# A change to a kernel

A Trainium2 kernel in raw Bass. Each change is traced through the code before it is run; then its result is given, and at the end why.

## The inputs

From the reference program:

~~~python
D_MODEL = 1024
BATCH = 1
SEQ = 512
DEPTH = 1
DEC_BATCH = 8
DEC_SEQ = 4
PAST_LEN = 1024
PAGE_SIZE = 128
D_A = D_MODEL // 2
G_A = 4
C_G = D_A // G_A
CHUNK = 128
HEAD_DIM = 64
H_G = 8
GROUPS = ((128, 1), (512, 4), (2048, 16))
N_GROUPS = 3
N_HEADS_B = H_G * N_GROUPS
D_QKV = N_HEADS_B * HEAD_DIM
D_B_OUT = H_G * HEAD_DIM
N_KEYS = 129
SUB_BLOCK = 128
ROT_DIM = HEAD_DIM // 4
ROPE_THETA = 500000.0
D_FF = 4 * D_MODEL
D_PLE = 256
D_IN = 2 * D_A + 3 * D_QKV + 2 * D_MODEL
EPS = 1e-6
NEG = -1e30
kernel_name = "gated_gmlp_dilated_attn_decoder_step"
_drawn_inputs = setup_inputs
def setup_inputs(seed: int = 0) -> dict:
    key = jax.random.key(seed)
    ks = jax.random.split(key, 32)
    f32 = jnp.float32
    def nrm(k, shape, scale=1.0):
        return jax.random.normal(k, shape, f32) * scale
    def gain(k, shape):
        return 1.0 + 0.05 * jax.random.normal(k, shape, f32)
    out = {
        "x_prompt": nrm(ks[0], (BATCH, SEQ, D_MODEL)),
        "x_sample": nrm(ks[1], (DEC_BATCH, DEC_SEQ, D_MODEL)),
        "p_prompt": nrm(ks[2], (DEPTH, BATCH, SEQ, D_PLE)),
        "p_sample": nrm(ks[3], (DEPTH, DEC_BATCH, DEC_SEQ, D_PLE)),
        "cache_kv_w128": nrm(ks[4], (DEPTH, DEC_BATCH, 2, min(GROUPS[0][0], PAST_LEN), H_G, HEAD_DIM)),
        "cache_kv_w512": nrm(ks[5], (DEPTH, DEC_BATCH, 2, min(GROUPS[1][0], PAST_LEN), H_G, HEAD_DIM)),
        "cache_kv_w2048": nrm(ks[6], (DEPTH, DEC_BATCH, 2, min(GROUPS[2][0], PAST_LEN), H_G, HEAD_DIM)),
        "g_mix": gain(ks[7], (DEPTH, D_MODEL)),
        "w_in": nrm(ks[8], (DEPTH, D_MODEL, D_IN), D_MODEL ** -0.5),
        "g_v": gain(ks[9], (DEPTH, D_A)),
        "w_s": nrm(ks[10], (DEPTH, G_A, CHUNK, CHUNK), CHUNK ** -0.5),
        "b_s": 1.0 + 0.1 * nrm(ks[11], (DEPTH, G_A, CHUNK)),
        "g_q": gain(ks[12], (DEPTH, HEAD_DIM)),
        "g_k": gain(ks[13], (DEPTH, HEAD_DIM)),
        "w_oa": nrm(ks[14], (DEPTH, D_A, D_MODEL), D_A ** -0.5),
        "w_ob": nrm(ks[15], (DEPTH, D_B_OUT, D_MODEL), D_B_OUT ** -0.5),
        "w_o": nrm(ks[16], (DEPTH, D_MODEL, D_MODEL), D_MODEL ** -0.5),
        "g_ffn": gain(ks[17], (DEPTH, D_MODEL)),
        "w_ff1": nrm(ks[18], (DEPTH, D_MODEL, D_FF), D_MODEL ** -0.5),
        "w_ff2": nrm(ks[19], (DEPTH, D_FF, D_MODEL), D_FF ** -0.5),
        "g_ple": gain(ks[20], (DEPTH, D_MODEL)),
        "w_ple_gate": nrm(ks[21], (DEPTH, D_MODEL, D_MODEL), D_MODEL ** -0.5),
        "w_ple_proj": nrm(ks[22], (DEPTH, D_PLE, D_MODEL), D_PLE ** -0.5),
    }
    return out
def setup_inputs(seed=0):
    import zlib
    import numpy as np
    out = dict(_drawn_inputs(seed))
    spreads = {}
    factors = {'g_q': 8.0, 'g_ple': 23.658}
    for name, (base, spread) in spreads.items():
        noise = np.random.default_rng([zlib.crc32(name.encode()), seed]).standard_normal(out[name].shape)
        drawn = base * np.exp(spread * noise) if base else spread * noise
        out[name] = __import__('jax').numpy.asarray(drawn.astype(out[name].dtype))
    for name, factor in factors.items():
        out[name] = (out[name] * factor).astype(out[name].dtype)
    return out
~~~

## The kernel

This version passes the check below. Parts that the changes do not touch are left out, as marked.

~~~python
import numpy as np
import concourse.bass as bass
from concourse import mybir
from contextlib import ExitStack
F32, F32R, BF16 = mybir.dt.float32, mybir.dt.float32r, mybir.dt.bfloat16
ALU, ACT, AX = mybir.AluOpType, mybir.ActivationFunctionType, mybir.AxisListType
D, SEQ, NB, T = 1024, 512, 8, 4
NS = NB * T
NT = SEQ + NS
HALF = NT // 2
H, HD, NG = 8, 64, 3
WIN = (128, 512, 1024)
QKV = H * NG * HD
DA, DPLE, DFF = 512, 256, 4096
KD = D // 128
# ... lines 16 to 18 left out
PANELS = []
# ... lines 20 to 26 left out
P_FF = len(PANELS)
NATURAL = ("k", "q", "v", "va")
COLS = {"oa": 512, "ob": 512, "pj": 1024}
UNITS = []
# ... lines 31 to 33 left out
U_FF = len(UNITS)
NFF = 4
FF_PANELS, FF_UNITS = 8, 16
P_PG, U_PG = P_FF + NFF * FF_PANELS, U_FF + NFF * FF_UNITS
STAGED = [k not in ("v", "ga", "gb", "pj") for (_, k, _, _, _) in UNITS]
# ... lines 39 to 45 left out
    return sum(1 for x in range(u + 1) if summed_by_act(x))
def sums_of_dve(u):
    return sum(1 for x in range(u + 1) if UNITS[x][1] in ("k", "q") and not summed_by_act(x))
def sq_count(u):
    return sum(1 for x in range(u + 1) if UNITS[x][1] in SQ_KINDS and not summed_by_act(x))
def root_place(n):
# ... lines 52 to 58 stand in the diff
    return U_FF + 2 * (p - P_FF + 1)
def kqn(u):
    return sum(1 for x in UNITS[:u] if x[1] in ("k", "q"))
def ff_panel(j, q):
    return P_FF + j * FF_PANELS + q
# ... lines 64 to 70 stand in the diff
ALL_PANELS = range(P_PG + 4)
SPLITS, PAIRS = [], []
# ... lines 73 to 76 left out
READY, PANEL_START, PAIR_FREE = {}, {}, {}
# ... lines 78 to 88 left out
        PAIR_FREE[PAIRS[_p]] = PAIR_FREE[PAIRS[_p] + 1] = len(READY)
# ... lines 90 to 103 left out
    uu = (u - U_FF) % FF_UNITS
# ... lines 105 to 116 left out
    _, kind, _, _, sub = UNITS[s]
    return sub == 0 and (kind in NATURAL or kind == "oa" or s == UNIT["u", 0])
def stores_heads(u):
    _, kind, g, _, sub = UNITS[u]
# ... lines 121 to 142 left out
CH_AT = {}
for _n, _s in enumerate(CH_SLOT):
    CH_AT.setdefault(_s, []).append(_n)
CH_FIRST = {(k, g): [c[:2] for c in CHUNKS].index((k, g)) for k in ("keys", "values") for g in range(NG)}
# ... lines 147 to 150 left out
    return sum(1 for c in CHUNKS[:n + 1] if c[0] == CHUNKS[n][0])
# ... lines 152 to 156 left out
TINDEX = {}
# ... lines 158 to 217 left out
STEPS = {s: small_steps(s) for s in range(SLOTS)}
def build(nc, t):
    ctx = ExitStack()
    with ctx:
        base = (nc.sbuf_base + 31) // 32 * 32
        A_H = 0
        A_W = A_H + 2 * KD * NT * 4
        A_C = A_W + 2 * 4096 + 4 * 8192
        A_QK = A_C + 4 * NT * 4
        A_QK1 = A_QK + KD * NT * 4
        A_V = A_QK1 + KD * NT * 4
        A_O = A_V + KD * NT * 4
        OB = 4 * H * 66 * 4
        A_F = A_O + 3 * OB
        A_X = A_O + KD * NT * 4
        A_R = A_F + 4096 + 8192
        A_S = A_R + RING * 4096
        ends = [0]
        def sb(name, shape, dt, at):
            size = int(np.prod(shape[1:])) * (2 if dt == BF16 else 4)
            ends[0] = max(ends[0], at + size)
            return nc.alloc_sbuf_tensor_at(name, shape, dt, offset=base + at)
        h_hi = sb("h_hi", [128, KD, NT], F32R, A_H)
        h_lo = sb("h_lo", [128, KD, NT], F32R, A_H + KD * NT * 4)
# ... lines 242 to 249 left out
        x2_hi = sb("x2_hi", [128, KD, NT], F32R, A_QK)
        x2_lo = sb("x2_lo", [128, KD, NT], F32R, A_V)
# ... lines 252 to 254 left out
        proj = sb("proj", [128, KD, NT], F32, A_QK1)
# ... lines 256 to 270 left out
        rb = sb("rb", [128, NT], F32, A_O + 2 * NT * 4)
        ss = sb("ss", [128, NT], F32, A_O + 3 * NT * 4)
        sqf = sb("sqf", [128, 2, NT], F32, A_O + 4 * NT * 4)
        xT = sb("xT", [128, KD, NT], F32, A_X)
# ... lines 275 to 287 left out
        at = A_S
# ... lines 289 to 295 left out
        A_K = at
# ... lines 297 to 299 left out
        A_T, XB = A_X + KD * NT * 4, 4 * HALF * 4
# ... lines 301 to 304 left out
        xc_hi = [sb(f"xc_hi{x}", [128, 4, HALF], F32R, xc_at[x][0]) for x in range(4)]
        xc_lo = [sb(f"xc_lo{x}", [128, 4, HALF], F32R, xc_at[x][1]) for x in range(4)]
        mixed_part = [sb(f"mixed_part{m}", [128, NT], F32, (A_R + 4 * NT * 4 + 8192, A_S + 8192)[m]) for m in range(2)]
        w_mixed = sb("w_mixed", [128, 2, 1024], F32, A_QK1)
        tc_hi = [sb(f"tc_hi{x}", [128, 4, HALF], F32R, A_QK + x * XB) for x in range(4)]
        tc_lo = [sb(f"tc_lo{x}", [128, 4, HALF], F32R, A_V + x * XB) for x in range(4)]
        wo_one_hi = sb("wo_one_hi", [128, 2, 512], F32R, A_R + 4 * NT * 4)
# ... lines 312 to 317 stand in the diff
        gk_b = sb("gk_b", [128, HD], F32, A_K + 3712)
        gcol = sb("gcol", [128, 3, KD], F32, A_K + 3968)
        mhalf = sb("mhalf", [128, 32], F32, A_K + 4064)
# ... lines 321 to 340 left out
        def sem(name):
            return ctx.enter_context(nc.semaphore(name))
        w_landed = [[sem(f"w_landed{x}{hh}") for hh in range(2)] for x in range(4)]
        w_hi_done, w_lo_done = sem("w_hi_done"), sem("w_lo_done")
        first_hi_done, first_lo_done = sem("first_hi_done"), sem("first_lo_done")
        unit_ready, unit_out, z_used = sem("unit_ready"), sem("unit_out"), sem("z_used")
# ... lines 347 to 377 left out
        w_summed, part_out = sem("w_summed"), sem("part_out")
# ... lines 379 to 384 stand in the diff
            if j is not None:
# ... lines 386 to 428 left out
        def chunk_count(n):
            return sum(16 * len(chunk_loads(x)) for x in range(n % RING, n + 1, RING) if (CHUNKS[x][1] == 2) == (CHUNKS[n][1] == 2))
# ... lines 431 to 436 stand in the diff
                engine.wait_ge(v_stored[g][i], V_STORES[g])
        FIN_STORES = [0, 0, 0]
        for u in range(U_FF):
# ... lines 440 to 465 left out
        def banks(u):
            return (gm[:, 0:2], gm[:, 2:4], psT, psSO)[bank_pair(u)]
        block = ctx.enter_context(nc.Block())
        @block.sync
        def _(sp):
# ... lines 471 to 513 left out
            for s in range(SLOTS):
# ... lines 515 to 561 left out
                if s == 89:
                    sp.wait_ge(t_ready, TINDEX[("sb",)] + 1)
                    sp.dma_start(pn[:], t["p_prompt"].rearrange("(b p) d -> p b d", p=128)).then_inc(p_in, 16)
# ... lines 565 to 570 stand in the diff
                    sp.wait_ge(y_first, 1)
                    sp.dma_start(t["y_prompt"].rearrange("(b p) d -> p b d", p=128)[:, 0:2, cols], xn[:, 0:2, cols]).then_inc(y_stored, 16)
                sp.wait_ge(y_nat, m1)
                sp.dma_start(t["y_sample"][:, cols], xs[:, cols]).then_inc(y_stored, 16)
                if m1 < KD:
                    sp.wait_ge(t_out, TINDEX[("y", m1 - 1)] + 1)
                    sp.dma_start(t["y_prompt"].rearrange("(b p) d -> p b d", p=128)[:, :, cols], xn[:, :, cols]).then_inc(y_stored, 16)
# ... lines 578 to 587 left out
        def _(act):
            steps = [0]
            def link(ins):
                steps[0] += 1
                ins.then_inc(act_step, 1)
                act.wait_ge(act_step, steps[0])
            def split_hi(pp, r, free):
                for hh in range(2):
                    act.wait_ge(w_landed[0][hh], (pp + 1) * 16)
                    if hh == 0 and free is not None:
# ... lines 598 to 604 stand in the diff
                pair_hi(p, hh, 0 if seven(p) else hh)
            def one_hi(p):
                n = SEVENS.index(p)
# ... lines 608 to 610 left out
                if n >= 2:
                    act.wait_ge(unit_ready, READY[SEVENS[n - 2], "p1"])
# ... lines 613 to 616 left out
            def part(p, n):
                first, second = mixed_part if p in MIXED else (sq[:, 0], sq[:, 1])
                bank, dst = ((1, first[:, 0:HALF]), (0, second[:, HALF:NT]), (1, first[:, HALF:NT]), (1, second[:, 0:HALF]))[n]
                act.wait_ge(unit_ready, READY[p, ("p1", "p5", "p6", "p7")[n]])
                x = SEVENS.index(p)
                if x:
                    act.wait_ge(unit_out, first_unit(SEVENS[x - 1]) + 1 + n % 2)
                if x == len(MIXED):
                    act.wait_ge(ss_done, KD)
# ... lines 626 to 635 stand in the diff
                    act.wait_ge(z_used, n - 2)
                    prev = [x for x in range(u) if zc(x) == n - 2 and STAGED[x]][0]
# ... lines 638 to 649 left out
            def evacuate(u):
# ... lines 651 to 658 left out
                def two(ap):
# ... lines 660 to 675 left out
                elif kind == "v":
# ... lines 677 to 686 left out
                    cols = slice(256 * i, 256 * i + 256)
# ... lines 688 to 694 left out
                elif kind in ("ga", "gb"):
# ... lines 696 to 710 left out
                    nc.scalar.activation(two(out), src, ACT.Tanh, scale=0.5).then_inc(unit_out, 1)
                elif kind == "pj":
                    if sub == 0:
# ... lines 714 to 719 stand in the diff
                if kind == "wo":
# ... lines 721 to 745 left out
            def square_x(m, n, zu):
                act.wait_ge(z_used, zu)
                if n >= 2:
                    act.wait_ge(ss_done, n - 1)
                nc.scalar.activation(sq[:, m % 2], xT[:, m], ACT.Square).then_inc(xsq, 1)
# ... lines 751 to 776 left out
            def gained_hi(n, m, zu):
                act.wait_ge(z_used, zu)
                if n == 1 and m == 0:
                    act.wait_ge(w_lo_done, SPLITS[ff_panel(NFF - 1, 5)] + 2)
                nc.scalar.activation(h_hi[:, m], xT[:, m], ACT.Copy, scale=gcol[:, n + 1, m:m + 1]).then_inc(h_hi_done, 1)
# ... lines 782 to 1015 left out
            def take_last():
                m = KD - 1
                n, cols = TINDEX[("y", m)], slice(128 * m, 128 * m + 128)
                act.wait_ge(y_half, 1)
                nc.scalar.copy(xn[:, 0:2, cols], psT[:, n % 2, 0:256].rearrange("p (a n) -> p a n", a=2)).then_inc(y_first, 1)
                act.wait_ge(t_ready, n + 1)
                nc.scalar.copy(xn[:, 2:4, cols], psT[:, (n + 1) % 2, 256:512].rearrange("p (a n) -> p a n", a=2)).then_inc(t_out, 1)
                act.wait_ge(t_out, n + 1)
# ... lines 1024 to 1039 stand in the diff
                    act.wait_ge(unit_ready, READY[U_FF - 1])
                    act.wait_ge(z_used, zc(UNIT["wo", 7]))
                nc.scalar.activation(x_gain[k // 4][:, k % 4], xT[:, k], ACT.Copy, scale=gcol[:, 1, k:k + 1]).then_inc(x_gained, 1)
# ... lines 1043 to 1048 left out
            def hidden_panel(p):
                j, q = divmod(p - P_FF, FF_PANELS)
                new, after = seven(p), seven(p + 1)
# ... lines 1052 to 1059 left out
                if not after:
                    raw_hi(p + 1, 0)
# ... lines 1062 to 1077 stand in the diff
                    else:
                        sums_hi(p + 1, 1, 1)
                        sums_hi(p + 1, 0, 2)
                    return
# ... lines 1082 to 1087 stand in the diff
                        combined_hi(1)
                    if p == P_FF + 1:
                        combined_hi(2 + sub)
                    if after and sub:
                        sums_hi(p + 1, 1, 1)
                    if q < 4:
# ... lines 1094 to 1101 stand in the diff
                if i < 3:
                    raw_hi(P_PG + i + 1, 0)
                    raw_hi(P_PG + i + 1, 1)
                for sub in range(2):
# ... lines 1106 to 1108 left out
                    if m == KD - 1:
                        for half in range(2):
                            act.wait_ge(half_z, half + 1)
                            cols = slice(half * HALF, (half + 1) * HALF)
# ... lines 1113 to 1120 left out
        def _(pe):
# ... lines 1122 to 1207 left out
            def unit(u):
# ... lines 1209 to 1211 left out
                else:
# ... lines 1213 to 1219 left out
                    elif kind in ("oa", "ob"):
                        k0 = 0 if kind == "oa" else 4
# ... lines 1222 to 1231 left out
            def pair_free(u):
# ... lines 1233 to 1235 left out
                elif u < U_FF:
                    pe.wait_ge(unit_out, u - 3)
                elif pair_before(u) is not None:
                    pe.wait_ge(unit_out, pair_before(u) + 1)
# ... lines 1240 to 1246 stand in the diff
                n, u, s = SEVENS.index(p), first_unit(p), PAIRS[p]
                (A, C), (Dd, B) = (banks(u)[:, 0], banks(u)[:, 1]), (banks(u + 1)[:, 0], banks(u + 1)[:, 1])
# ... lines 1249 to 1256 stand in the diff
                pe.wait_ge(w_lo_done, SPLITS[p] + 2)
                pair_free(u)
                product(p, "p2", A, bd[0], x21, True)
# ... lines 1260 to 1273 stand in the diff
                if n >= 2:
# ... lines 1275 to 1484 left out
            def early_and_late(p, early):
                j, u = (p - P_FF) // FF_PANELS, U_FF + 2 * (p - P_FF)
                r = PAIRS[p] // 2 % 2
                for k0, k1 in ((0, early), (early, KD)):
                    for sub in range(2):
                        if k0 == 0:
                            pair_free(u + sub)
                        for k in range(k0, k1):
                            if sub == 0:
                                if k % 4 == 0:
                                    pe.wait_ge(w_lo_done, SPLITS[p] + k // 4 + 1)
                                pe.wait_ge(hid_lo, j * KD + (k + 1))
                            wh, wl = [x[:, r, k * 256 + 128 * sub:k * 256 + 128 * sub + 128] for x in (w_hi, w_lo)]
                            for w, x, first, end in ((wh, x2_hi, k == 0, False), (wh, x2_lo, False, False), (wl, x2_hi, False, k == KD - 1)):
# ... lines 1499 to 1504 stand in the diff
                if seven(p):
# ... lines 1506 to 1513 stand in the diff
                    uu = 2 * q + sub
                    u = U_FF + j * FF_UNITS + uu
# ... lines 1516 to 1538 left out
        def _(dve):
            steps = [0]
            vec = nc.vector
            def link(ins):
                steps[0] += 1
                ins.then_inc(dve_step, 1)
                dve.wait_ge(dve_step, steps[0])
            def split_lo(pp, r):
                for hh in range(2):
                    dve.wait_ge(w_hi_done, pp * 2 + (hh + 1))
                    cols = slice(hh * 1024, hh * 1024 + 1024)
                    vec.tensor_tensor(w_lo[:, r, cols], w_raw[:, hh], w_hi[:, r, cols].bitcast(F32),
                                      ALU.subtract).then_inc(w_lo_done, 1)
            def pair_lo(p, hh, n):
                x = PAIRS[p] + n
                dve.wait_ge(w_hi_done, SPLITS[p] + ((2, 3, 4)[n] if seven(p) else n + 1))
                vec.tensor_tensor(w_pair(w_lo, x).rearrange("p (k n) -> p k n", k=4), raw(p, hh),
                                  w_pair(w_hi, x).rearrange("p (k n) -> p k n", k=4).bitcast(F32), ALU.subtract).then_inc(w_lo_done, 1)
# ... lines 1557 to 1560 left out
            def add_blocks(p, n):
                top, low = [[raw(p, hh)[:, :, 128 * m:128 * m + 128] for m in range(2)] for hh in range(2)]
                out, other = ((low[1], top[1]), (top[1], top[0]), (top[0], low[1]), (low[0], top[0]))[n]
                if n == 0:
                    dve.wait_ge(w_lo_done, SPLITS[p] + 2)
                else:
                    dve.wait_ge(w_summed, 4 * SEVENS.index(p) + n)
                vec.tensor_tensor(out, out, other, ALU.add).then_inc(w_summed, 1)
            def add_parts(p, m):
                u = first_unit(p) + m
                dve.wait_ge(unit_ready, READY[p, ("p3", "p7")[m]])
                dve.wait_ge(part_out, 4 * SEVENS.index(p) + 3 + m)
# ... lines 1573 to 1593 stand in the diff
                dve.wait_ge(unit_out, first_unit(p) + m + 1)
                x = xT[:, 2 * PANELS[p][2] + m]
                vec.tensor_tensor(x, x, z[:, m], (ALU.add, ALU.subtract)[m]).then_inc(z_used, 1)
# ... lines 1597 to 1619 left out
            def combine_mixed(n):
                first, second = slice(0, HALF), slice(HALF, NT)
# ... lines 1622 to 1637 left out
            def combine(n):
                first, second = slice(0, HALF), slice(HALF, NT)
                out, in0, in1, op = ((0, x_gain[1][:, :, second], x_gain[0][:, :, second], ALU.subtract),
                                     (1, x_gain[0][:, :, first], x_gain[0][:, :, second], ALU.subtract),
                                     (1, xc_sum[1][:], x_gain[1][:, :, second], ALU.add),
                                     (1, xc_sum[1][:], x_gain[1][:, :, first], ALU.subtract))[n]
                dve.wait_ge(x_gained, KD)
                if n >= 2:
                    dve.wait_ge(xc_summed, 4 + n)
                    dve.wait_ge(xc_hi_done, 4 + n)
                vec.tensor_tensor(xc_sum[out][:], in0, in1, op).then_inc(xc_summed, 1)
            def combined_lo(n):
                x, src, scale = ((2, 0, 1.0), (0, 1, 1.0), (1, 1, -1.0), (3, 1, 1.0))[n]
                dve.wait_ge(xc_summed, 4 + n + 1)
                dve.wait_ge(xc_hi_done, 4 + n + 1)
                vec.scalar_tensor_tensor(out=xc_lo[x][:], in0=xc_sum[src][:], scalar=scale, in1=xc_hi[x][:].bitcast(F32), op0=ALU.mult,
                                         op1=ALU.subtract).then_inc(xc_lo_done, 1)
# ... lines 1655 to 1783 left out
            def take_values(n):
                _, g, j, nk = CHUNKS[n]
                c = kv[:, n % RING, 0:nk]
                first = n == CH_FIRST["values", 0]
# ... lines 1788 to 1797 left out
            def add_to_x(m, zslot):
                vec.tensor_tensor(xT[:, m], xT[:, m], z[:, zslot], ALU.add).then_inc(z_used, 1)
            def norm_mean(n):
                dve.wait_ge(n_sum, 2 * n + 1)
                link(vec.tensor_scalar(st[:, 0, 16:20], psO[:, 0:4], 1.0 / D, EPS, ALU.mult, ALU.add))
                vec.tensor_scalar(st[0:NS, 0, 20:21], psO[0:NS, 4:5], 1.0 / D, EPS, ALU.mult, ALU.add).then_inc(n_ms, 1)
            def norm_diagonals(n):
# ... lines 1805 to 1807 left out
                vec.tensor_scalar(sqf[0:NS, 0, SEQ:NT], ident[0:NS, 0:NS], st[0:NS, 0, 20:21], None, ALU.mult).then_inc(n_diag, 1)
            def norm_rows(n):
# ... lines 1810 to 1817 stand in the diff
                                         op0=ALU.mult, op1=ALU.subtract).then_inc(h_lo_done, 1)
            def scaled_unit(u, r):
                dve.wait_ge(unit_ready, READY[u])
                vec.tensor_tensor(z[:, r].rearrange("p (n c) -> p n c", n=2), banks(u)[:, :, 0:HALF],
                                  rb[:].rearrange("p (n c) -> p n c", n=2), ALU.mult).then_inc(unit_out, 1)
                dve.wait_ge(unit_out, u + 1)
# ... lines 1824 to 1841 left out
            def tile_half_lo(a, half):
                dve.wait_ge(h_hi_done, 2 * a + half + 1)
                at = (slice(None), slice(4 * half, 4 * half + 4), slice(128 * a, 128 * a + 128))
# ... lines 1845 to 1875 left out
            for s in range(SLOTS):
# ... lines 1877 to 2040 left out
                first = CH_AT.get(s, [])[:1] if kind in ("k", "q") and sub < 2 else []
# ... lines 2042 to 2047 left out
                for n in CH_AT.get(s, [])[len(first):]:
                    (take_keys if CHUNKS[n][0] == "keys" else take_values)(n)
# ... lines 2050 to 2124 stand in the diff
            gained_lo(1, KD - 1)
            pair_lo(P_PG + 1, 0, 0)
            pair_lo(P_PG + 1, 1, 1)
            norm_mean(1)
            norm_diagonals(1)
            norm_rows(1)
            def finish_block(m):
# ... lines 2132 to 2137 stand in the diff
                m, u = KD - 1, U_PG + KD - 1
                r = (zc(u) - 1) % 2
                cols = slice(half * HALF, (half + 1) * HALF)
                dve.wait_ge(half_ready, half + 1)
                vec.tensor_tensor(z[:, r, cols], banks(u)[:, half, 0:HALF], rb[:, cols], ALU.mult).then_inc(half_z, 1)
# ... lines 2143 to 2162 left out
        def _(pool):
            steps = [0]
            gp = nc.gpsimd
            def link(ins):
                steps[0] += 1
                ins.then_inc(pool_step, 1)
                pool.wait_ge(pool_step, steps[0])
# ... lines 2170 to 2216 left out
            for s in range(SLOTS):
# ... lines 2218 to 2262 left out
                    last.then_inc(va_rstd, 1)
                    pool.wait_ge(va_rstd, 1)
# ... lines 2265 to 2270 stand in the diff
                    copy_window((j * 2 + (8 + q // 4), q % 4))
# ... lines 2272 to 2277 stand in the diff
            for j in range(NFF):
                window_parts(j, j == NFF - 1)
# ... lines 2280 to 2285 left out
    before = np.where(k >= q, zero, no)
# ... lines 2287 to 2355 left out
~~~

## The check

Each version is built for the chip and then run in the instruction-level simulator with its race detector on. The run must end, and the outputs must be finite and agree with the reference within bounds. A version can fail by a data race, a semaphore race, a deadlock, NaN or inf, wrong values, a read of memory that it has not written, or a refusal by the build. The simulator fills memory that was never written with NaN and refuses most reads of bytes that still belong to an earlier tile.

## Change 1, to the kernel above

~~~diff
--- before.py
+++ after.py
@@ -52,7 +52,7 @@
     return ((1, 16), (1, 24), (0, 24), (0, 8))[n % 4]
 GELU = [u for u in range(U_FF) if UNITS[u][1] in ("va", "u")]
 def zc(u):
-    return sum(STAGED[:u + 1]) + max(0, u + 1 - U_FF)
+    return sum(STAGED[:u + 1]) + sum(x >= U_PG or (x - U_FF) % FF_UNITS < KD for x in range(U_FF, u + 1))
 def panel_end(p):
     if p < P_FF:
         return max(u for u in range(U_FF) if UNITS[u][0] == p) + 1
@@ -64,7 +64,9 @@
 MIXED = [PANELS.index(("wo", 0, i)) for i in (2, 3)]
 def seven(p):
     j, q = divmod(p - P_FF, FF_PANELS)
-    return p in MIXED or P_FF <= p < P_PG and q < 4 and (j > 0 or q >= 2)
+    return p in MIXED or P_FF <= p < P_PG and (q < 4 and (j > 0 or q >= 2) or q >= 6 and j < NFF - 1)
+def hidden(p):
+    return P_FF <= p < P_PG and (p - P_FF) % FF_PANELS < 4
 SEVENS = [p for p in range(P_PG) if seven(p)]
 def first_unit(p):
     return UNIT["wo", 2 * PANELS[p][2]] if p in MIXED else U_FF + 2 * (p - P_FF)
@@ -312,6 +314,17 @@
         wo_one_lo = sb("wo_one_lo", [128, 2, 512], F32R, A_R + 4 * NT * 4 + 4096)
         xc_sum = [sb(f"xc_sum{x}", [128, 4, HALF], F32, xc_at[3][x]) for x in range(2)]
         x_gain = [sb(f"x_gain{x}", [128, 4, NT], F32, (A_QK, A_V)[x] + 4 * NT * 4) for x in range(2)]
+        y_at = [(A_QK1 + 2 * x * XB, A_QK1 + (2 * x + 1) * XB) for x in range(2)]
+        y_hi = [sb(f"y_hi{x}", [128, 4, HALF], F32R, y_at[x][0]) for x in range(2)]
+        y_lo = [sb(f"y_lo{x}", [128, 4, HALF], F32R, y_at[x][1]) for x in range(2)]
+        y_hi += [x2_hi[:, 0:4, HALF:NT], sb("y_hi3", [128, 4, HALF], F32R, A_O + 4 * NT * 4)]
+        y_piece_at = (A_T + 6 * XB + 8192, A_K + 2816, A_K + 4448, A_K + 4448 + HALF * 4)
+        y_piece = [sb(f"y_lo3_{k}", [128, HALF], F32R, at) for k, at in enumerate(y_piece_at)]
+        y_lo += [x2_lo[:, 0:4, HALF:NT]]
+        y_sum = [sb(f"y_sum{x}", [128, 4, HALF], F32, y_at[x][1]) for x in range(2)]
+        y_sum += [sb(f"y_sum{2 + x}", [128, 4, NT], F32, (A_V, A_QK)[x])[:, :, HALF:NT] for x in range(2)]
+        y_third_sum = [sb(f"y_sum4_{k}", [128, HALF], F32, at) for k, at in enumerate(y_piece_at)]
+        assert y_piece_at[0] + HALF * 4 <= A_K + 1792
         ones = sb("ones", [128, 128], F32, A_K + 2304)
         cs = sb("cs", [128, 5, 2, 16], F32, A_K + 2816)
         gq_b = sb("gq_b", [128, HD], F32, A_K + 3456)
@@ -379,6 +392,10 @@
         half_ready, half_z, half_x = sem("half_ready"), sem("half_z"), sem("half_x")
         xsq, ss_done, hid_hi, hid_lo = sem("xsq"), sem("ss_done"), sem("hid_hi"), sem("hid_lo")
         n_sum, n_ms, n_pow, n_diag, gate_tanh = (sem("n_sum"), sem("n_ms"), sem("n_pow"), sem("n_diag"), sem("gate_tanh"))
+        relu_done, x_added, head_used = sem("relu_done"), sem("x_added"), sem("head_used")
+        y_summed, y_second, y_third, y_joined, y_hi_done, y_lo_done = (sem("y_summed"), sem("y_second"), sem("y_third"), sem("y_joined"),
+                                                                       sem("y_hi_done"), sem("y_lo_done"))
+        proj_out, proj_back = sem("proj_out"), sem("proj_back")
         zeroed, y_nat, y_stored = sem("zeroed"), sem("y_nat"), sem("y_stored")
         dve_step, pool_step, act_step = sem("dve_step"), sem("pool_step"), sem("act_step")
         def wview(p, hh, j=None):
@@ -431,6 +448,7 @@
         def landed(n):
             return (late_landed if CHUNKS[n][1] == 2 else chunk_landed)[n % RING]
         q_rows = nc.dram_tensor("q_rows", [NG, NS, 512], F32, kind="Internal").ap()
+        proj_rows = nc.dram_tensor("proj_rows", [128, KD, NT], F32, kind="Internal").ap()
         V_STORES = [16, 16 * 4, 16 * 4]
         def wait_values(engine, g):
             for i in range(2):
@@ -565,6 +583,10 @@
                     sp.dma_start(pns[:], t["p_sample"]).then_inc(p_in, 16)
             for p in range(P_FF, P_PG + 4):
                 load_panel(p)
+                if ff_panel(NFF - 1, 3) <= p < ff_panel(NFF - 1, 7):
+                    m = 2 * (p - ff_panel(NFF - 1, 3))
+                    sp.wait_ge(unit_ready, READY[ff_panel(NFF - 2, 7), "p7"])
+                    sp.dma_start(proj[:, m:m + 2], proj_rows[:, m:m + 2]).then_inc(proj_back, 16)
             for m0, m1 in ((0, 4), (4, 7), (7, 8)):
                 cols = slice(128 * m0, 128 * m1)
                 if m1 == KD:
@@ -598,7 +620,11 @@
                         act.wait_ge(unit_ready, free)
                     nc.scalar.copy(w_hi[:, r, hh * 1024:(hh + 1) * 1024], w_raw[:, hh]).then_inc(w_hi_done, 1)
             def pair_hi(p, hh, n):
-                act.wait_ge(unit_ready, PAIR_FREE[PAIRS[p] + n - 4])
+                j, q = divmod(p - P_FF, FF_PANELS)
+                if n == 2 and q == 6 and P_FF <= p < P_PG:
+                    act.wait_ge(head_used, j + 1)
+                else:
+                    act.wait_ge(unit_ready, PAIR_FREE[PAIRS[p] + n - 4])
                 nc.scalar.copy(w_pair(w_hi, PAIRS[p] + n).rearrange("p (k n) -> p k n", k=4), raw(p, hh)).then_inc(w_hi_done, 1)
             def raw_hi(p, hh):
                 act.wait_ge(w_landed[raw_set(p)][hh], raw_loads(p) * 16)
@@ -626,10 +652,27 @@
                 u = first_unit(p)
                 src = banks(u + 1)[:, 1, 0:HALF] if bank else banks(u)[:, 1, 0:HALF]
                 nc.scalar.copy(dst, src).then_inc(part_out, 1)
-            def squares_hi(p, m):
+            def squares(p, m):
                 j, uu = divmod(2 * (p - P_FF) + m, FF_UNITS)
-                act.wait_ge(z_used, j * FF_UNITS + zc(U_FF) + uu)
-                nc.scalar.copy(x2_hi[:, uu], z[:, m]).then_inc(hid_hi, 1)
+                act.wait_ge(relu_done, 2 * sum(hidden(x) for x in SEVENS if x < p) + m + 1)
+                nc.scalar.activation(x2_hi[:, uu], z[:, m], ACT.Square).then_inc(hid_hi, 1)
+                act.wait_ge(hid_hi, j * KD + uu + 1)
+                nc.scalar.activation(z[:, m], z[:, m], ACT.Square).then_inc(z_used, 1)
+            def combined_hidden_hi(j, n):
+                if n == 0:
+                    act.wait_ge(y_summed, 4 * j + 4)
+                    nc.scalar.copy(y_hi[0][:], y_sum[0][:]).then_inc(y_hi_done, 1)
+                elif n == 1:
+                    act.wait_ge(y_second, 4 * j + 4)
+                    nc.scalar.mul(y_hi[1][:], y_sum[1][:], -1.0).then_inc(y_hi_done, 1)
+                elif n == 3:
+                    act.wait_ge(y_third, 4 * j + 4)
+                    for k in range(4):
+                        last = nc.scalar.copy(y_hi[3][:, k], y_third_sum[k][:])
+                    last.then_inc(y_hi_done, 1)
+                else:
+                    act.wait_ge(y_joined, 3 * j + 3)
+                    nc.scalar.copy(y_hi[2], y_sum[2]).then_inc(y_hi_done, 1)
             def stage_slot(u):
                 n = zc(u)
                 if n > 2:
@@ -714,6 +757,9 @@
                         act.wait_ge(h_lo_done, HP)
                         act.wait_ge(z_used, zc(UNIT["wo", 6]))
                     nc.scalar.copy(two(proj[:, sub]), src).then_inc(unit_out, 1)
+                    if sub % 2:
+                        act.wait_ge(unit_out, u + 1)
+                        act.dma_start(proj_rows[:, sub - 1:sub + 1], proj[:, sub - 1:sub + 1]).then_inc(proj_out, 16)
                 else:
                     r = stage_slot(u)
                     nc.scalar.copy(two(z[:, r]), src).then_inc(unit_out, 1)
@@ -1024,16 +1070,14 @@
                 act.dma_start(t["y_prompt"].rearrange("(b p) d -> p b d", p=128)[:, 2:4, cols], xn[:, 2:4, cols]).then_inc(y_stored, 16)
             def hidden_unit(j, uu):
                 u = U_FF + j * FF_UNITS + uu
-                act.wait_ge(unit_ready, READY[u])
-                act.wait_ge(z_used, j * FF_UNITS + (zc(U_FF) + uu) - 2)
-                r = (zc(U_FF) - 1 + uu) % 2
-                nc.scalar.activation(z[:, r].rearrange("p (n c) -> p n c", n=2), banks(u)[:, :, 0:HALF], ACT.Relu).then_inc(unit_out, 1)
+                r = (zc(u) - 1) % 2
                 act.wait_ge(unit_out, u + 1)
                 nc.scalar.activation(x2_hi[:, uu], z[:, r], ACT.Square).then_inc(hid_hi, 1)
                 if uu == 0:
                     act.wait_ge(n_sum, 2)
                 if uu >= 2:
                     act.wait_ge(hid_lo, j * KD + (uu - 1))
+                    act.wait_ge(y_summed, uu - 1)
                 nc.scalar.activation(sqf[:, uu % 2], z[:, r], ACT.Square).then_inc(z_used, 1)
             def gain_x(k):
                 if k == 0:
@@ -1062,16 +1106,18 @@
                 if p == P_FF:
                     gain_x(0)
                     gain_x(1)
-                if p != SEVENS[0] and (after or not new):
+                if after or not new:
                     raw_hi(p + 1, 1)
                 if new:
                     part(p, 1)
-                    if p == SEVENS[0]:
-                        raw_hi(p + 1, 1)
+                    if q == 6:
+                        combined_hidden_hi(j, 2)
                     part(p, 2)
-                if seven(p - 1):
-                    squares_hi(p - 1, 0)
-                    squares_hi(p - 1, 1)
+                if seven(p - 1) and hidden(p - 1):
+                    squares(p - 1, 0)
+                    squares(p - 1, 1)
+                if q == 4 and j < NFF - 1:
+                    combined_hidden_hi(j, 0)
                 if new:
                     if not after:
                         raw_hi(p + 1, 1)
@@ -1082,6 +1128,9 @@
                 if p == P_FF:
                     for k in range(2, KD):
                         gain_x(k)
+                if q == 5 and j < NFF - 1:
+                    combined_hidden_hi(j, 1)
+                    combined_hidden_hi(j, 3)
                 for sub in range(2):
                     if p == P_FF and sub:
                         combined_hi(0)
@@ -1094,8 +1143,9 @@
                         hidden_unit(j, 2 * q + sub)
                     if j == NFF - 1:
                         m = 2 * q + sub - 8
-                        square_x(m, KD + m, j * FF_UNITS + (zc(U_FF) + 8 + m))
-                        gained_hi(1, m, j * FF_UNITS + (zc(U_FF) + 8 + m))
+                        act.wait_ge(unit_out, U_FF + j * FF_UNITS + 8 + m + 1)
+                        square_x(m, KD + m, zc(U_PG - 1))
+                        gained_hi(1, m, zc(U_PG - 1))
             for p in range(P_FF, P_PG):
                 hidden_panel(p)
             for i in range(4):
@@ -1240,7 +1290,8 @@
             def product(p, name, bank, w, x, start):
                 for k in range(4):
                     for wx, xx in ((0, 0), (0, 1), (1, 0)):
-                        last = nc.tensor.matmul(bank[:, 0:HALF], w[wx][:, k], x[xx][:, k], start=start and k == 0 and wx == xx,
+                        xk = x[xx][k][:] if x[xx] is y_piece else x[xx][:, k]
+                        last = nc.tensor.matmul(bank[:, 0:HALF], w[wx][:, k], xk, start=start and k == 0 and wx == xx,
                                                 stop=k == 3 and wx == 1, skip_group_check=True)
                 last.then_inc(unit_ready, 1)
             def seven_products(p):
@@ -1249,8 +1300,17 @@
                 one = one_place(p)
                 bd, yu, wv = [[[block_of(w_pair(x, s + y), m) for x in (w_hi, w_lo)] for m in range(2)] for y in range(3)]
                 first, second = slice(0, HALF), slice(HALF, NT)
-                x11, x21, x22 = [[x[:, k:k + 4, cols] for x in (h_hi, h_lo)] for k, cols in ((0, first), (4, first), (4, second))]
-                t1, t2, t3, t4 = [[tc_hi[x], tc_lo[x]] if p in MIXED else [xc_hi[x], xc_lo[x]] for x in range(4)]
+                inner = p not in MIXED and not hidden(p)
+                x11, x21, x22 = [[x[:, k:k + 4, cols] for x in ((x2_hi, x2_lo) if inner else (h_hi, h_lo))]
+                                 for k, cols in ((0, first), (4, first), (4, second))]
+                if inner:
+                    t1, t2, t3 = [[y_hi[x], y_lo[x]] for x in range(3)]
+                    t4 = [y_hi[3], y_piece]
+                else:
+                    t1, t2, t3, t4 = [[tc_hi[x], tc_lo[x]] if p in MIXED else [xc_hi[x], xc_lo[x]] for x in range(4)]
+                def combined(x):
+                    if inner:
+                        pe.wait_ge(y_lo_done, 4 * ((p - P_FF) // FF_PANELS) + x)
                 pe.wait_ge(w_lo_done, SPLITS[p] + 1)
                 pair_free(u + 1)
                 product(p, "p1", B, one, x11, True)
@@ -1260,14 +1320,18 @@
                 pe.wait_ge(w_lo_done, SPLITS[p] + 3)
                 if n in (0, len(MIXED)):
                     pe.wait_ge(xc_lo_done, 4 if n == 0 else 8)
+                combined(1)
                 product(p, "p5", C, yu[1], t1, True)
                 pe.wait_ge(w_lo_done, SPLITS[p] + 4)
                 pe.wait_ge(part_out, 4 * n + 1)
+                combined(2)
                 product(p, "p6", B, wv[0], t2, False)
+                combined(3)
                 product(p, "p4", Dd, bd[1], t4, True)
                 pe.wait_ge(part_out, 4 * n + 2)
                 product(p, "p3", C, yu[0], x22, False)
                 pe.wait_ge(part_out, 4 * n + 3)
+                combined(4)
                 product(p, "p7", B, wv[1], t3, False)
             def t_bank(job):
                 n = TINDEX[job]
@@ -1499,6 +1563,8 @@
                                 for half in range(2):
                                     last = nc.tensor.matmul(banks(u + sub)[:, half, 0:HALF], w, x[:, k, half * HALF:(half + 1) * HALF],
                                                             start=first, stop=end, skip_group_check=True)
+                        if early == 4 and k0 == 0 and sub:
+                            last.then_inc(head_used, 1)
                         if k1 == KD:
                             last.then_inc(unit_ready, 1)
             def hidden_panel(p):
@@ -1506,8 +1572,8 @@
                     seven_products(p)
                     return
                 j, q = divmod(p - P_FF, FF_PANELS)
-                if q == 4:
-                    early_and_late(p, 6)
+                if q == 4 or q == 5 and j < NFF - 1:
+                    early_and_late(p, 6 if q == 4 else 4)
                     return
                 r = weights_in(p)
                 for sub in range(2):
@@ -1573,21 +1639,51 @@
                 j, uu = divmod(2 * (p - P_FF) + m, FF_UNITS)
                 if p in MIXED:
                     dve.wait_ge(z_used, zc(first_unit(p)) - 1)
+                elif uu >= KD:
+                    dve.wait_ge(z_used, zc(u))
+                    dve.wait_ge(hid_lo, (j + 1) * KD)
+                    dve.wait_ge(y_third, 4 * j + 4)
+                    dve.wait_ge(x_added, 4 * j + max(0, uu - 13))
                 elif uu >= 2:
-                    dve.wait_ge(hid_hi, j * KD + uu - 1)
+                    dve.wait_ge(z_used, zc(u) - 2)
                     dve.wait_ge(hid_lo, j * KD + uu - 1)
-                else:
-                    dve.wait_ge(z_used, j * FF_UNITS + zc(U_FF) - 1)
+                    if j < NFF - 1:
+                        dve.wait_ge(y_summed, 4 * j + min(uu - 1, 4))
+                        dve.wait_ge(y_third, 4 * j + max(0, uu - 5))
+                else:
+                    dve.wait_ge(x_added, 4 * j)
                 vec.tensor_tensor(z[:, m].rearrange("p (n c) -> p n c", n=2), banks(u)[:, :, 0:HALF],
                                   (mixed_part[m] if p in MIXED else sq[:, m]).rearrange("p (n c) -> p n c", n=2),
                                   ALU.add).then_inc(unit_out, 1)
-            def square_parts(p, m):
+            def relu_parts(p, m):
                 dve.wait_ge(unit_out, U_FF + 2 * (p - P_FF) + m + 1)
-                vec.scalar_tensor_tensor(out=z[:, m], in0=z[:, m], scalar=0.0, in1=z[:, m], op0=(ALU.max, ALU.min)[m],
-                                         op1=ALU.mult).then_inc(z_used, 1)
+                vec.scalar_tensor_tensor(out=z[:, m], in0=z[:, m], scalar=0.0, in1=rb[:], op0=(ALU.max, ALU.min)[m],
+                                         op1=ALU.mult).then_inc(relu_done, 1)
+            def unit_to_x(j, uu):
+                u = U_FF + j * FF_UNITS + uu
+                dve.wait_ge(unit_ready, READY[u])
+                if uu >= 12:
+                    dve.wait_ge(x_added, 4 * j)
+                two = xT[:, uu - 8].rearrange("p (n c) -> p n c", n=2)
+                vec.tensor_tensor(two, two, banks(u)[:, :, 0:HALF], ALU.add).then_inc(unit_out, 1)
+            def combined_hidden_lo(j, n):
+                dve.wait_ge(y_hi_done, 4 * j + (1, 2, 4, 3)[n])
+                if n == 0:
+                    dve.wait_ge(y_second, 4 * j + 4)
+                if n == 1:
+                    dve.wait_ge(y_third, 4 * j + 4)
+                if n < 2:
+                    vec.scalar_tensor_tensor(out=y_lo[n][:], in0=y_sum[n][:], scalar=(1.0, -1.0)[n], in1=y_hi[n][:].bitcast(F32),
+                                             op0=ALU.mult, op1=ALU.subtract).then_inc(y_lo_done, 1)
+                elif n == 2:
+                    vec.tensor_tensor(y_lo[2], y_sum[2], y_hi[2].bitcast(F32), ALU.subtract).then_inc(y_lo_done, 1)
+                else:
+                    for k in range(4):
+                        last = vec.tensor_tensor(y_piece[k][:], y_third_sum[k][:], y_hi[3][:, k].bitcast(F32), ALU.subtract)
+                    last.then_inc(y_lo_done, 1)
             def squares_lo(p, m):
                 j, uu = divmod(2 * (p - P_FF) + m, FF_UNITS)
-                dve.wait_ge(z_used, j * FF_UNITS + (zc(U_FF) + uu))
+                dve.wait_ge(z_used, zc(U_FF + 2 * (p - P_FF) + m))
                 dve.wait_ge(hid_hi, j * KD + (uu + 1))
                 vec.tensor_tensor(x2_lo[:, uu], z[:, m], x2_hi[:, uu].bitcast(F32), ALU.subtract).then_inc(hid_lo, 1)
             def add_to_mixed(p, m):
@@ -1810,8 +1906,6 @@
                 dve.wait_ge(n_sum, 2 * n + 2)
                 link(vec.tensor_copy(rb[:, 0:SEQ], psS[:]))
                 link(vec.tensor_copy(rb[:, SEQ:NT], psO[:, 0:NS]))
-                if n == 0:
-                    link(vec.tensor_tensor(rb[:], rb[:], rb[:], ALU.mult))
             def gained_lo(n, m):
                 dve.wait_ge(h_hi_done, 3 * KD + 3 + n * KD + m + 1)
                 vec.scalar_tensor_tensor(out=h_lo[:, m], in0=xT[:, m], scalar=gcol[:, n + 1, m:m + 1], in1=h_hi[:, m].bitcast(F32),
@@ -2050,75 +2144,92 @@
                 if s in KEYS_END:
                     mask_weights(KEYS_END.index(s))
             norm_rows(0)
-            def hidden_unit(j, uu):
-                dve.wait_ge(z_used, j * FF_UNITS + (zc(U_FF) + uu))
-                dve.wait_ge(hid_hi, j * KD + (uu + 1))
+            def hidden_relu(uu):
+                u = U_FF + uu
+                dve.wait_ge(unit_ready, READY[u])
+                dve.wait_ge(z_used, zc(u) - 2)
+                vec.scalar_tensor_tensor(out=z[:, (zc(u) - 1) % 2].rearrange("p (n c) -> p n c", n=2), in0=banks(u)[:, :, 0:HALF], scalar=0.0,
+                                         in1=rb[:].rearrange("p (n c) -> p n c", n=2), op0=ALU.max, op1=ALU.mult).then_inc(unit_out, 1)
+            def hidden_unit_lo(uu):
+                dve.wait_ge(z_used, zc(U_FF + uu))
+                dve.wait_ge(hid_hi, uu + 1)
                 vec.tensor_tensor(x2_lo[:, uu], sqf[:, uu % 2], x2_hi[:, uu].bitcast(F32), ALU.subtract).then_inc(hid_lo, 1)
             def hidden_panel(p):
                 j, q = divmod(p - P_FF, FF_PANELS)
                 new, after = seven(p), seven(p + 1)
+                inner = new and not hidden(p)
                 if seven(p - 1) and not new:
                     add_parts(p - 1, 0)
                 if new and not seven(p - 1):
                     pair_lo(p, 0, 2)
+                if p == P_FF + 2:
+                    hidden_unit_lo(3)
                 if after:
                     one_lo(p + 1)
                 else:
                     pair_lo(p + 1, 0, 0)
+                if p == P_FF + 1:
+                    hidden_unit_lo(1)
                 if not new and not after:
                     pair_lo(p + 1, 1, 1)
                 if seven(p - 1):
                     add_parts(p - 1, 1)
                 if after:
                     pair_lo(p + 1, 1, 0)
-                if seven(p - 1):
-                    square_parts(p - 1, 0)
-                if after:
-                    add_blocks(p + 1, 0)
-                if seven(p - 1):
-                    square_parts(p - 1, 1)
-                if after:
-                    add_blocks(p + 1, 1)
-                if seven(p - 1):
-                    squares_lo(p - 1, 0)
-                if after:
-                    add_blocks(p + 1, 2)
-                if seven(p - 1):
-                    squares_lo(p - 1, 1)
-                if after:
-                    add_blocks(p + 1, 3)
+                if q == 5 and j < NFF - 1:
+                    unit_to_x(j, 8)
+                    unit_to_x(j, 9)
+                for m in range(2):
+                    if seven(p - 1) and hidden(p - 1):
+                        relu_parts(p - 1, m)
+                    if after:
+                        add_blocks(p + 1, m)
+                if q == 6 and inner:
+                    combined_hidden_lo(j, 2)
+                for m in range(2):
+                    if seven(p - 1) and hidden(p - 1):
+                        squares_lo(p - 1, m)
+                    if after:
+                        add_blocks(p + 1, 2 + m)
+                if q == 6 and inner:
+                    unit_to_x(j, 10)
+                    unit_to_x(j, 11)
                 if new:
+                    pair_lo(p + 1, 1, 1)
                     if after:
-                        pair_lo(p + 1, 1, 1)
                         add_parts(p, 0)
                         pair_lo(p + 1, 0, 2)
-                    else:
-                        pair_lo(p + 1, 1, 1)
                     return
                 if p == P_FF:
                     combine(0)
                     combine(1)
-                for sub in range(2):
-                    uu = 2 * q + sub
-                    if after and sub:
+                    hidden_relu(0)
+                    combined_lo(0)
+                    hidden_unit_lo(0)
+                    combined_lo(1)
+                    combine(2)
+                    hidden_relu(1)
+                elif p == P_FF + 1:
+                    combined_lo(2)
+                    combine(3)
+                    hidden_relu(2)
+                    combined_lo(3)
+                    hidden_unit_lo(2)
+                    pair_lo(p + 1, 1, 1)
+                    hidden_relu(3)
+                elif j < NFF - 1:
+                    if q == 5:
+                        combined_hidden_lo(j, 0)
+                        combined_hidden_lo(j, 1)
+                        combined_hidden_lo(j, 3)
                         pair_lo(p + 1, 1, 1)
-                    if p == P_FF + 1 and sub == 0:
-                        combined_lo(2)
-                        combine(3)
-                    if q < 4:
-                        hidden_unit(j, uu)
-                        if p == P_FF and sub == 0:
-                            combined_lo(0)
-                            combined_lo(1)
-                            combine(2)
-                        if p == P_FF + 1 and sub == 0:
-                            combined_lo(3)
-                    else:
+                else:
+                    for sub in range(2):
+                        uu = 2 * q + sub
                         if uu == 8:
                             dve.wait_ge(hid_lo, j * KD + KD)
-                        scaled_unit(U_FF + j * FF_UNITS + uu, (zc(U_FF) - 1 + uu) % 2)
-                        add_to_x(uu - 8, (zc(U_FF) - 1 + uu) % 2)
-                        if j == NFF - 1 and uu >= 9:
+                        unit_to_x(j, uu)
+                        if uu >= 9:
                             gained_lo(1, uu - 9)
             for p in range(P_FF, P_PG):
                 hidden_panel(p)
@@ -2132,6 +2243,8 @@
                 u = U_PG + m
                 r = (zc(u) - 1) % 2
                 dve.wait_ge(gate_tanh, m + 1)
+                if m == 0:
+                    dve.wait_ge(proj_back, 16 * 4)
                 link(vec.scalar_tensor_tensor(out=z[:, r], in0=z[:, r], scalar=1.0, in1=proj[:, m], op0=ALU.add, op1=ALU.mult))
                 vec.scalar_tensor_tensor(out=xT[:, m], in0=z[:, r], scalar=0.5, in1=xT[:, m], op0=ALU.mult, op1=ALU.add).then_inc(z_used, 1)
             def finish_half(half):
@@ -2265,6 +2378,35 @@
                 if kind == "wo":
                     add_square(2 * i + sub, 2 * i + sub)
             norm_inverse(0)
+            def combine_hidden(p, m):
+                u = U_FF + 2 * (p - P_FF) + m
+                j, uu = divmod(u - U_FF, FF_UNITS)
+                src = z[:, m] if seven(p) else sqf[:, uu % 2]
+                first, second = src[:, 0:HALF], src[:, HALF:NT]
+                if u == U_FF:
+                    pool.wait_ge(proj_out, 16 * 4)
+                if uu == 0 and j:
+                    pool.wait_ge(unit_ready, READY[ff_panel(j - 1, 7), "p7"])
+                pool.wait_ge(z_used, zc(u))
+                k = uu % 4
+                if uu < 4:
+                    gp.tensor_tensor(y_sum[0][:, k], first, second, ALU.subtract).then_inc(y_summed, 1)
+                else:
+                    pool.wait_ge(y_summed, 4 * j + 4)
+                    gp.tensor_tensor(y_sum[1][:, k], y_sum[0][:, k], second, ALU.add).then_inc(y_second, 1)
+                    pool.wait_ge(y_second, 4 * j + k + 1)
+                    gp.tensor_tensor(y_third_sum[k][:], y_sum[1][:, k], first, ALU.subtract).then_inc(y_third, 1)
+            def join_head(j):
+                pool.wait_ge(head_used, j + 1)
+                pool.wait_ge(hid_lo, KD * (j + 1))
+                gp.tensor_tensor(y_sum[2], x2_lo[:, 4:8, HALF:NT].bitcast(F32), y_lo[2].bitcast(F32), ALU.subtract).then_inc(y_joined, 1)
+                gp.tensor_tensor(y_sum[3], x2_hi[:, 4:8, HALF:NT].bitcast(F32), y_hi[2].bitcast(F32), ALU.subtract).then_inc(y_joined, 1)
+                pool.wait_ge(y_joined, 3 * j + 2)
+                gp.tensor_tensor(y_sum[2], y_sum[2], y_sum[3], ALU.add).then_inc(y_joined, 1)
+            def parts_to_x(p, m):
+                pool.wait_ge(unit_out, first_unit(p) + m + 1)
+                x = xT[:, 2 * (p - P_FF) % FF_UNITS + m - KD]
+                gp.tensor_tensor(x, x, z[:, m], (ALU.add, ALU.subtract)[m]).then_inc(x_added, 1)
             def window_parts(j, final=False):
                 for q in range(FF_PANELS):
                     pool.wait_ge(unit_ready, PANEL_START[ff_panel(j, q)])
@@ -2272,6 +2414,15 @@
                     copy_states(1, j * 4 + q // 2, q % 2, 2)
                     if q % 2:
                         copy_states(0, j * 4 + q // 2, 0, 1)
+                    p = ff_panel(j, q)
+                    if seven(p - 1) and not hidden(p - 1) and j + q:
+                        parts_to_x(p - 1, 0)
+                        parts_to_x(p - 1, 1)
+                    if hidden(p - 1) and not final:
+                        combine_hidden(p - 1, 0)
+                        combine_hidden(p - 1, 1)
+                    if q == 5 and not final:
+                        join_head(j)
                     if final and q >= 4:
                         for m in (2 * (q - 4), 2 * (q - 4) + 1):
                             add_square(m, KD + m)
~~~

### Trace

**1. Hunks in order.**
- `zc` counts only units with `uu < KD` per round, then gate units.
- `seven` gains q = 6, 7 for j < 3. `hidden` is new.
- New SBUF views: `y_hi`, `y_lo`, `y_piece`, `y_sum`, `y_third_sum`.
- New semaphores and the DRAM scratch `proj_rows`. SP reloads `proj`.
- ACT: `pair_hi` waits `head_used`. `squares`, `combined_hidden_hi`, the `proj` spill, `hidden_unit`, and the `hidden_panel` order change, as do the waits of `square_x`.
- PE: `product` takes pieces, `seven_products` takes x2, and `early_and_late` runs with 4 at q = 5.
- DVE: `add_parts`, `relu_parts`, `unit_to_x`, `combined_hidden_lo`, unsquared `rb`, and a reordered `hidden_panel`.
- Pool: `combine_hidden`, `join_head`, `parts_to_x`.

**2. Addresses.** NT*4 = 2176 and XB = 4*272*4 = 4352. `y_at` covers A_QK1 .. A_QK1+17408, exactly `proj`. `y_hi[3]` covers A_O+8704 .. +13056, exactly `sqf`. The piece at A_K+2816 ends at 3904, over `cs`, `gq_b` and part of `gk_b`, short of `gcol` at 3968. The pieces at 4448 start past `mhalf`, which ends at 4192; their far neighbours and the final total are not printed. `cs`, `gq_b` and `gk_b` have names of the attention phase; their readers are left out.

**3. Does `proj` survive?** Odd `sub` waits `unit_out >= u + 1` and spills two rows, four DMAs in all. Pool's first write waits `proj_out, 16 * 4`, the full count, so no partial completion passes. SP reloads at p = ff(3,3)..ff(3,6), m = 0, 2, 4, 6, after `READY[ff_panel(NFF - 2, 7), "p7"]`. That product follows every y read on PE and waits all `y_lo_done`, which follow the Pool, ACT and DVE reads. The write to `proj_rows` precedes it through the same chain. DVE waits `proj_back` 64 at the first gate block. SP stalls ahead of panel ff(3,4), while finishing ff(2,7) only needs earlier loads, so no cycle forms.

**4. Is the algebra the same?** The old set is t1 = X11-X12, t2 = -(X11-X12+X22), t4 = X11-X12+X22-X21, t3 = X22-X12. Pool forms `first - second` for uu 0..3, adds `second` of uu 4..7, then subtracts `first`. `join_head` subtracts rows 0..3 from rows 4..7 in the second half, lo and hi, and adds them. `mul(..., -1.0)` with scalar -1.0 in the lo half matches. All four agree.

**5. Unsquared `rb`.** `relu_parts` makes max(v,0)*rb, or min(-v,0)*rb for the negated m = 1. Squaring gives relu²·rb² in both. `unit_to_x` then adds without scale. `hidden_relu` does the same for j = 0, q < 2. The gate's `norm_rows(1)` never squared, so it is unaffected.

**6. Counts of the y semaphores.** ACT order is n = 0 (q4), 1, 3 (q5), 2 (q6). DVE waits `(1, 2, 4, 3)[n]`, which gives 1, 2, 4, 3: correct. DVE completes 0, 1, 3, 2, and PE's `combined(1)` p5/t1, `combined(2)` p6/t2, `combined(3)` p4/t4, `combined(4)` p7/t3 agree. For j = 2 the base 8 matches.

**7. In-place overwrites.** `y_lo[0]` lies on `y_sum[0]`; Pool reads the latter until `y_second` = 4j+4, and DVE waits it. `y_lo[1]` on `y_sum[1]` waits `y_third`. `y_lo[2]` on `y_sum[2]` follows `y_hi_done` 4j+4, after ACT's read. `y_sum[3]` is `x2_hi[:, 0:4, HALF:NT]`; ACT overwrites it only after `y_joined` 3j+3, when Pool's last read is done.

**8. Does the join hit live PE operands?** The q = 4 panel finishes before q = 5 begins. `head_used` rides on the last k = 3, sub = 1 matmul of q = 5. The Trainium skill's TensorE page says matmuls complete in program order, so one increment covers them all. Later reads use x2[0:4] first half and x2[4:8] both halves, untouched by the join. `hid_lo` 8(j+1) covers the sources.

**9. Weight slot for q = 6, n = 2.** `PAIRS[p] - 2` is pair 0 of q = 5, holding k 0..3. Its last reader is the head, so `head_used, j + 1` suffices. Runs of six sevens take 18 pairs, even, so `PAIRS[p] // 2 % 2` still aligns if the start was even.

**10. z reuse.** uu = 2: `z_used` zc-2, `hid_lo` 8j+1, `y_summed` 4j+1. uu = 7: `y_summed` 4j+4, `y_third` 4j+2, which is Pool's read of uu = 5. uu = 12, 13: `y_third` 4j+4 covers uu 6 and 7. uu = 14, 15: `x_added` 4j+1, 4j+2, the reads of 12 and 13. uu = 0, 1 of the next round: 4 per round. The in-place square on ACT waits `relu_done` and `hid_hi`. Each reader is covered.

**11. sqf in round 0.** ACT's uu = 2 waits `hid_lo` 1 and `y_summed` 1; uu = 3 waits 2 and 2. Pool's combine for panel 0 runs at window q = 1, once panel 0 is ready, so it needs nothing ACT issues later. `y_hi[3]` waits `y_third` 4, after all sqf readers.

**12. Deadlock at P_FF and P_FF+1?** DVE: relu 0, `combined_lo(0)`, lo 0, `combined_lo(1)`, `combine(2)`, relu 1. ACT: unit 0, `combined_hi(0)`, `combined_hi(1)`, unit 1. They mesh. Next, DVE: lo 1, blocks, `combined_lo(2)`, `combine(3)`, relu 2, `combined_lo(3)`, lo 2, `pair_lo`, relu 3. ACT: `combined_hi(2)`, unit 2, `combined_hi(3)`, `sums_hi`, unit 3. Unit 3 needs `hid_lo` 2, from lo 1. DVE's lo 3 follows `pair_lo(p, 0, 2)`, which needs ACT only past unit 3. No cycle.

**13. Deadlock at q = 4..7?** ACT at q4 waits `y_summed`, from windows 1 and 2. At q5 it waits `y_second` and `y_third`, from windows 3 and 4, which need ACT's squares through q4 only. At q6 it waits `y_joined`, from window 5; PE's head needs no q6 work. DVE's `unit_to_x` 8, 9 precede its q5 combines, and 10, 11 precede `add_parts(p, 0)`, so `unit_out` stays in unit order. DVE's unit 14 needs Pool window 7, which needs only `PANEL_START`. Unit 0 of the next round needs Pool's add of unit 15, which DVE emits first in that stage.

**14. xT.** DVE adds rows 0..3 and Pool rows 4..7 for j < 3. `2 * (p - P_FF) % 16 + m - 8` gives 4..7. In j = 3 DVE waits `x_added` 12 for uu >= 12. `gain_x` reads precede through `x_gained`. The final `square_x` waits `unit_out` of its own unit, and `zc(U_PG - 1)` equals all hidden increments.

**15. Reuse across rounds.** Pool's uu = 0 write for j > 0 waits `READY[ff_panel(j - 1, 7), "p7"]`. The next round's x2 writes follow `add_parts` of q = 0, whose p3 comes after that p7 in PE order. `y_hi` and the pieces inherit this.

**16. Operands.** All Pool operands are SBUF, as required by the Trainium skill's PSUM page. `product` indexes `x[xx][k][:]` only when the list is `y_piece`. Writers of `y_hi` and `y_lo` use the F32R views.

**17. Weighing.** No fault is established. The riskiest access is Pool's overwrite of the x2 second halves, closed by `pool.wait_ge(head_used, j + 1)`. Next are the `y_piece` addresses, whose neighbours are partly left out; the assert guards only the first. The forecast is that the version passes.

Verdict before the run: it passes the check (chance of passing: 77 in 100).

### Result

The version passed the check.

## Why change 1 passed

A near version failed with a data race:

~~~text
RaceCondition: Single-core race (core 0)
WRITE(w_hi_52) without proper synchronization with prior op READ(w_hi_52) which is PE instruction #4440, but this WRITE is only synchronized with PE instructions through #4438.
Prior Instruction I-8377 :  PE Matmult out=[dt.float32@psT_set+512:[[1024, 128], [1, 272]]] in=[dt.float32r@h_lo_50_set+2448:[[4352, 128], [1, 272]], dt.float32r@w_hi_52_set+1024:[[4096, 128], [1, 128]]] start_tensor_calc=False stop_tensor_calc=False tile_size=(128, 128) tile_position=(0, 0) 
[cut]
~~~

From that version to this one:

~~~diff
--- before.py
+++ after.py
@@ -622,5 +622,5 @@
             def pair_hi(p, hh, n):
                 j, q = divmod(p - P_FF, FF_PANELS)
-                if n == 2 and q == 6 and p < P_PG:
+                if n == 2 and q == 6 and P_FF <= p < P_PG:
                     act.wait_ge(head_used, j + 1)
                 else:
~~~

`pair_hi` serves two kinds of seven-product panel: the feed-forward ones and the two in `MIXED`, which lie below `P_FF`. For those `p - P_FF` is negative, and Python's `divmod` gives a q from 0 to 7 with j below 0. The panel list is left out, but q = 6 just below `P_FF` means panel `P_FF - 2`. The `pj` branch waits `zc(UNIT["wo", 6])`, which suggests that the `pj` panel stands last; then the second mixed panel, `wo` panel 3, gives j = -1, q = 6.

The near version, with only `p < P_PG`, would then take `act.wait_ge(head_used, j + 1)`, a wait for 0 that holds nothing. It would also skip `PAIR_FREE[PAIRS[p] + n - 4]`, and ACT would copy into a `w_hi` pair that PE still reads. Its message names a WRITE of `w_hi_52` ordered only through PE #4438 against a read in #4440. That read's moving operand is `h_lo_50`, not `x2`, which fits a panel outside the new inner products. Its offset 2448 = 4*544 + 272 is row block 4, second half, and its bank is a second one, as in product p3 of a seven-product panel. The weight offset 1024 is pair slot 1, which fits `yu` of the first mixed panel, exactly `PAIRS[p] - 2` for the second.

`P_FF <= p < P_PG` sends the mixed panel back to `act.wait_ge(unit_ready, PAIR_FREE[...])`, which also protected it in the first kernel. For true q = 6 panels, j runs from 0 to 2, and `head_used` rises at the last head matmul of q = 5. The deciding rule comes from the code and the message: the copy must wait for the last matmul that reads its slot.

On a chip. No chip run of this version is shown, and a pass in the simulator leaves that open.

The trace in hindsight. The forecast was right, but Step 9, which decided the weight slot, closed only the feed-forward q = 6 case. It never tried `pair_hi` with a panel of `MIXED`, where the lower bound `P_FF <= p` does its work.

Step 13 is false in "which needs only `PANEL_START`": window 7 also runs `parts_to_x`, which waits `unit_out` of units 12 and 13. DVE emits those before unit 14, so no cycle follows.

Step 2 left the neighbours of `y_piece` and the readers of `cs` and `gq_b` to left-out lines; step 12 rests partly on the left-out placing of `pair_hi` calls. The pass settles these doubts for the simulator.

To carry over. When a branch inside a shared helper replaces a slot wait by a new semaphore, evaluate its condition for every caller's panel, including negative differences through `divmod`, and check that the wait value is above zero there.
